# A change to a kernel

A Trainium2 kernel in raw Bass. Each change is traced through the code before it is run; then its result is given, and at the end why.

## The inputs

From the reference program:

~~~python
D_MODEL = 2048
BATCH = 1
SEQ = 512
DEPTH = 1
CHUNK = 64
Q_BLOCK = 128
HEAD_DIM = 128
N_FOX_HEADS = 8
N_SB_HEADS = 8
D_FOX = N_FOX_HEADS * HEAD_DIM
D_SB = N_SB_HEADS * HEAD_DIM
D_MIX = D_FOX + D_SB
D_IN = 4 * D_FOX + 3 * D_SB + N_FOX_HEADS
N_KEYS = 128
N_EXPERTS = N_KEYS * N_KEYS
PEER_HEADS = 8
PEER_TOPK = 16
PEER_DKEY = 256
PEER_HALF = PEER_DKEY // 2
PEER_TOK_BLOCK = 128
EPS = 1e-6
kernel_name = "fox_stickbreak_peer_hybrid_block"
_drawn_inputs = setup_inputs
def setup_inputs(seed: int = 0) -> dict:
    key = jax.random.key(seed)
    ks = jax.random.split(key, 14)
    f32 = jnp.float32
    nrm = lambda k, shape, scale: jax.random.normal(k, shape, f32) * scale
    return {
        "x": jax.random.normal(ks[0], (BATCH, SEQ, D_MODEL), f32),
        "attn_norm_g": 1.0 + nrm(ks[1], (DEPTH, D_MODEL), 0.02),
        "w_in": nrm(ks[2], (DEPTH, D_MODEL, D_IN), D_MODEL ** -0.5),
        "b_forget": 3.0 + nrm(ks[3], (DEPTH, N_FOX_HEADS), 0.5),
        "q_norm_g": 1.0 + nrm(ks[4], (DEPTH, HEAD_DIM), 0.02),
        "k_norm_g": 1.0 + nrm(ks[5], (DEPTH, HEAD_DIM), 0.02),
        "w_out": nrm(ks[6], (DEPTH, D_MIX, D_MODEL), D_MIX ** -0.5),
        "ffn_norm_g": 1.0 + nrm(ks[7], (DEPTH, D_MODEL), 0.02),
        "w_peer_q": nrm(ks[8], (DEPTH, D_MODEL, PEER_HEADS * PEER_DKEY), D_MODEL ** -0.5),
        "peer_sub_keys": nrm(ks[9], (DEPTH, PEER_HEADS, 2, N_KEYS, PEER_HALF), PEER_HALF ** -0.5),
        "peer_u": nrm(ks[10], (DEPTH, N_EXPERTS, D_MODEL), D_MODEL ** -0.5),
        "peer_v": nrm(ks[11], (DEPTH, N_EXPERTS, D_MODEL), PEER_HEADS ** -0.5),
    }
def setup_inputs(seed=0):
    import zlib
    import numpy as np
    out = dict(_drawn_inputs(seed))
    spreads = {}
    factors = {'q_norm_g': 7.606, 'k_norm_g': 6.608}
    for name, (base, spread) in spreads.items():
        noise = np.random.default_rng([zlib.crc32(name.encode()), seed]).standard_normal(out[name].shape)
        drawn = base * np.exp(spread * noise) if base else spread * noise
        out[name] = __import__('jax').numpy.asarray(drawn.astype(out[name].dtype))
    for name, factor in factors.items():
        out[name] = (out[name] * factor).astype(out[name].dtype)
    return out
~~~

## The kernel

This version passes the check below. Parts that the changes do not touch are left out, as marked.

~~~python
from contextlib import ExitStack
import concourse.bass as bass
from concourse import mybir
F32 = mybir.dt.float32
F32R = mybir.dt.float32r
BF16 = mybir.dt.bfloat16
U32 = mybir.dt.uint32
ALU = mybir.AluOpType
ACT = mybir.ActivationFunctionType
AX = mybir.AxisListType
P = 128
T = 512
# ... lines 13 to 17 left out
NSB = 8
HEADS = NFOX + NSB
PH = 8
TOPK = 16
NKEYS = 128
GRP = 4
NGRP = NKEYS // GRP
CH = D // 512
LAG = 17
DB = TB - 1
TD = DB * P
PT = 32
PB = 16
UT = TD - PT - PB
FULL = UT // 32
PQ = P // PT
# ... lines 34 to 58 stand in the diff
LOWEST = -3.0e38
MASKED = -1.0e30
N_V = 1
N_VEND = N_V + CH * (HEADS // 4)
N_FOX = N_VEND
N_SB = N_FOX + 3 * NFOX
N_OUT = N_SB + 2 * NSB
# ... lines 66 to 68 left out
OUT_LAST = [N_OUT + OUT_ORDER.index((_c, 3)) for _c in range(CH)]
N_PQ = N_OUT + CH * (HEADS // 4)
N_PRO = N_PQ + 2 * PH
N_MAIN = N_PRO + GRP * LAG
N_TAIL = N_MAIN + 2 * GRP * NMAIN
N_END = N_TAIL + GRP * LAG
# ... lines 75 to 81 stand in the diff
ROW_BUFS = 3
TURN_AHEAD = 3
FC = 40
TAIL_SETS = [(0,)] + [(_r, _r + 1) for _r in range(1, LAG, 2)]
SET_START = [sum(CH * len(_q) for _q in TAIL_SETS[:_n]) for _n in range(len(TAIL_SETS))]
TAIL_UNITS = [(_n, _c, _r) for _n, _q in enumerate(TAIL_SETS) for _c in range(CH) for _r in _q]
assert LAG % 2 == 1 and len(TAIL_UNITS) == GRP * LAG
SLOT_COUNTS = [GM - (_r % 5 == 4) for _r in range(NMAIN)]
_rest = SLOTS - sum(SLOT_COUNTS) - 1
# ... lines 91 to 96 left out
assert GROUP_SLOTS[-1].stop == SLOTS and max(SLOT_COUNTS) <= GM
V_ORDER = [0, *range(LAG, NGRP), *range(1, LAG)]
# ... lines 99 to 102 left out
for _j in range(TB):
# ... lines 104 to 107 left out
def build(nc, x, attn_g, w_f, w_in, b_forget, q_g, k_g, w_out, ffn_g, ffn_row, w_pq, sub_keys, u, v, u_rows,
          v_rows, out):
    ctx = ExitStack()
    with ctx:
        def sb(name, shape, dt=F32):
            return ctx.enter_context(nc.sbuf_tensor(name, shape, dt))
        def sem(name):
            return ctx.enter_context(nc.semaphore(name))
        gate_dram = nc.dram_tensor("gate_scratch", [NGRP, P, NGC, GRP * GT], F32, kind="Internal").ap()
        act_dram = nc.dram_tensor("act_scratch", [NKEYS, P, UT], F32, kind="Internal").ap()
        pair_dram = nc.dram_tensor("pair_scratch", [PB, D], F32, kind="Internal").ap()
        acc_dram = nc.dram_tensor("acc_scratch", [P, DB, D], F32, kind="Internal").ap()
        acc = sb("acc", [P, TB, D])
        mixed = acc[:].rearrange("p a b -> p (a b)")
        xh = sb("xh", [P, KC, T], F32R)
        xl = sb("xl", [P, KC, T], F32R)
        raw = [sb(f"raw{s}", [P, D]) for s in range(2)]
        wh = [sb(f"wh{s}", [P, D], F32R) for s in range(2)]
        wl = [sb(f"wl{s}", [P, D], F32R) for s in range(2)]
        gh = sb("gh", [P, GRP * TD], F32R)
        gl = sb("gl", [P, GRP * TD], F32R)
        ident = sb("ident", [P, P])
        ones = sb("ones", [P, P])
        iota128 = sb("iota128", [P, P])
        iota16 = sb("iota16", [P, TOPK])
        gains = sb("gains", [P, 2, KC])
        qk_gain = sb("qk_gain", [P, 3])
        bf = sb("bf", [PH, 1])
        eps = sb("eps", [P, 1])
        stat = sb("stat", [P, 16])
# ... lines 138 to 144 stand in the diff
        pair_x = acc[:, 0, :]
        pair_rows = [acc[:, 1 + b, :] for b in range(2)]
        squares = at(11408, 1024).bitcast(BF16)
        part = at(12000, TB * CH).rearrange("p (t c) -> p t c", t=TB)
# ... lines 149 to 154 left out
        zeros = at(o_, 512)
# ... lines 156 to 180 left out
        top_i = top_flat.bitcast(U32).rearrange("p (b h c k) -> p b h c k", b=TB, h=PH, c=2)
        idx_f = top_flat.rearrange("p (b h c k) -> p b h c k", b=TB, h=PH, c=2)
        best = at(6144, 512).rearrange("p (b h k) -> p b h k", b=TB, h=PH)
        weight = at(6144, 512).rearrange("p (r k) -> p r k", k=TOPK)
        pos_flat = at(6656, 512).bitcast(U32)
        pos = pos_flat.rearrange("p (b h k) -> p b h k", b=TB, h=PH)
        cand = at(7168, 1024).rearrange("p (b n) -> p b n", b=TB)
        pos2 = [at(7168 + 512 * c, 512).bitcast(U32) for c in range(2)]
        pos2f = [at(7168 + 512 * c, 512) for c in range(2)]
        slots = [at(4096 + 256 * q, 256).rearrange("p (a b) -> p a b", a=2) for q in range(3)]
        slots = [slots[0], slots[1], slots[2], slots[0]]
        slotT = [at(o, 384).rearrange("p (a b) -> p a b", a=3) for o in (6656, 8192)]
        gsum = at(4864, 2 * TB * PH)
        p_idx = at(4928, PN).bitcast(U32)
# ... lines 195 to 202 stand in the diff
        h_out = [at(9616 + D, UT), at(9616 + D + UT, UT)]
        hot_gate = [at(8592, 512), at(8592 + 512, 512)]
        rows_g = [at(0, D), at(D, D), at(4096 + 2 * GRP * TD, D)]
        dots = at(9216, 2 * GM)
        h_grp = at(4096, GRP * TD)
        g_grp = at(4096 + GRP * TD, GRP * TD)
        psum = ctx.enter_context(nc.psum_tensor("bank", [P, 8 * 512], F32))
        banks = [psum[:, 512 * b:512 * b + 512] for b in range(8)]
        gemm_bank = [banks[4], banks[5]]
        main_bank = [banks[4], banks[3]]
        TURN_BANKS = [banks[b] for b in (6, 7, 0, 1, 2, 3)]
        CHUNK_BANKS = [[banks[6], banks[7], banks[4], banks[5]], banks[0:4]]
        V_BANKS = [banks[0:4], banks[4:8], banks[0:4], [banks[6], banks[7], banks[0], banks[1]]]
        GATE_BANKS = [banks[6], banks[7], banks[3], banks[1]]
# ... lines 217 to 222 stand in the diff
        act_groups = act_dram.rearrange("(g e) p t -> g p e t", e=GRP)
        x_loaded = [sem(f"x_loaded{tb}") for tb in range(TB)]
        gain_loaded = sem("gain_loaded")
        const_loaded = sem("const_loaded")
        const_base = sem("const_base")
# ... lines 228 to 282 left out
        slots_turned = sem("slots_turned")
        slotT_done = sem("slotT_done")
        hot_done = sem("hot_done")
# ... lines 286 to 291 stand in the diff
        h_done = sem("h_done")
        h_stored = [sem(f"h_stored{s}") for s in range(2)]
        grp_loaded = sem("grp_loaded")
# ... lines 295 to 300 left out
        chosen_done = sem("chosen_done")
# ... lines 302 to 318 left out
        gwt_done = sem("gwt_done")
# ... lines 320 to 326 left out
        def load(sp, k, src, i=0, stride=0):
# ... lines 328 to 381 left out
        def add_chunk(dve, k, done, c, set_, i=0, stride=0, dstride=0):
            for tb, bank in enumerate(set_):
# ... lines 384 to 389 left out
                nc.vector.tensor_tensor(dst, bank[:], dst, ALU.add).then_inc(chunk_out, 1)
        def add_sets(dve, k, c):
            dve.wait_ge(unit_done, k + 1)
            dst = acc[:, 0:DB, c * 512:(c + 1) * 512]
            nc.vector.tensor_tensor(dst, dense_sum[c % 2], dst, ALU.add).then_inc(chunk_out, DB)
# ... lines 395 to 445 left out
        def scale_rows(dve, z, tb, cols=slice(0, D)):
            dve.wait_ge(inv_done, TB * z + tb + 1)
            nc.vector.tensor_scalar(rows[tb][:, cols], acc[:, tb, cols], stat[:, 8 + tb:9 + tb], None,
                                    ALU.mult).then_inc(row_scaled, 1)
# ... lines 450 to 459 left out
        def tail_weights(buf, r, j=None):
            q = (r + 1) // 2
            first = 8 * (q % 2) + 4 * (r - TAIL_SETS[q][0])
            if j is None:
                return buf[:, first:first + GRP, 0:TD].rearrange("p e (c t) -> p e c t", t=GT)
            return buf[:, first + j, 0:TD]
# ... lines 466 to 474 left out
        def mixed_at(h):
            if isinstance(h, int):
                return mixed[:, h * T:(h + 1) * T]
            return mixed[:, bass.ds(h * T, T)]
        @block.sync
        def _(sp):
            for tb in range(TB):
                sp.dma_start(acc[:, tb, :], x[tb * P:(tb + 1) * P, :]).then_inc(x_loaded[tb], 16)
            sp.dma_start(raw[0][:, 0:KC * PH], w_f).then_inc(raw_loaded[0], 16)
            sp.dma_start(gains[:, 0, :], attn_g).then_inc(const_loaded, 16)
            sp.dma_start(gains[:, 1, :], ffn_g).then_inc(const_loaded, 16)
# ... lines 486 to 496 stand in the diff
            for n in range(3):
                load(sp, N_OUT + n, w_out[n])
            for tb in range(DB):
                load_x(tb)
            for n in (3, 4):
                load(sp, N_OUT + n, w_out[n])
            load(sp, N_OUT + 5, w_out[5])
            load_x(DB)
            sp.dma_start(x_tok, ffn_row.partition_broadcast(P)).then_inc(gain_loaded, 16)
# ... lines 506 to 511 stand in the diff
            sp.wait_ge(chunk_out, 8 + 16)
            sp.dma_start(acc_dram, acc[:, 0:DB, :]).then_inc(acc_stored, 16)
            sp.wait_ge(xl_done, 32)
# ... lines 515 to 518 left out
            for q in range(PQ):
                sp.dma_start(pair_x[q * PT:(q + 1) * PT], rows[DB - 1][P - PT:P]).then_inc(pair_ready, 16)
            sp.dma_start(pair_dram, rows[DB - 1][P - PT - PB:P - PT]).then_inc(side_stored, 16)
            with sp.Fori(1, (2 * PH - 2) // 2) as i:
                for k in (2, 3):
                    load(sp, N_PQ + k, w_pq[i * 2 + k], i, 2)
            load(sp, N_PRO, u[0])
            load(sp, N_PRO + 1, u[1])
            def store_h(et, m, slot, i=0, ms=0):
                evacuated(sp, m, i, ms)
                sp.dma_start(act_dram[et], h_out[slot]).then_inc(h_stored[slot], 16)
            sp.sem_inc(gate_stored, 16)
            for s in range(2):
                sp.sem_inc(h_stored[s], 16)
            for k in range(N_PROUNITS - 1):
                load(sp, N_PRO + k + 2, u[k + 2])
                if k:
                    store_h(k - 1, M_PRO + k - 1, (k - 1) % 2)
                if k == 9:
                    sp.wait_ge(all_chosen, 1)
                    for q in range(QB):
                        sp.dma_start(pb_idx[q * PB:(q + 1) * PB],
                                     p_all[P - PT - PB:P - PT, q * NB:(q + 1) * NB]).then_inc(side_chosen, 16)
                if k == DOT_UNITS[PN - 1] + 1:
                    sp.wait_ge(pair_used, PN)
                    sp.wait_ge(side_stored, 16)
                    for q in range(QB):
                        sp.dma_start(pair_x[q * PB:(q + 1) * PB], pair_dram).then_inc(side_ready, 16)
                if k == DOT_UNITS[-1] + 3:
                    sp.wait_ge(pair_act, 2)
                    sp.wait_ge(side_one, 1)
                    for q in range(QB):
                        sp.dma_start(p_h[P - PT - PB:P - PT, q * NB:(q + 1) * NB],
                                     pb_dots[q * PB:(q + 1) * PB]).then_inc(side_back, 16)
# ... lines 553 to 562 stand in the diff
                    sp.wait_ge(h_stored[s], V_ORDER[r] * 32 + 48)
                sp.dma_start(h_grp.rearrange("p (e t) -> p e t", e=GRP)[:, :, 0:UT],
# ... lines 565 to 571 stand in the diff
            load_gates(V_ORDER[0])
            for k in (N_PROUNITS - 2, N_PROUNITS - 1):
                store_h(k, M_PRO + k, k % 2)
            def main_sp(g, v_units, v_next, last):
                for k in range(8):
                    kk = k + 2
                    if kk < 4:
                        src = u[g * 4 + (GRP * LAG + kk)]
                    elif kk < 8:
                        src = v[v_units + (kk - 4)]
                    elif not last:
                        src = u[g * 4 + (GRP * (LAG + 1) + kk - 8)]
# ... lines 584 to 590 left out
            with sp.Fori(1, NMAIN - 1) as g:
# ... lines 592 to 615 left out
            sp.wait_ge(gather_used, 2 * SLOTS)
# ... lines 617 to 623 left out
        def _(pool):
# ... lines 625 to 629 left out
            nc.gpsimd.memset(minus, -1.0)
            nc.gpsimd.memset(zeros, 0.0).then_inc(const_base, 1)
            pool.wait_ge(const_base, 1)
            nc.gpsimd.iota(iota128[:], [[1, P]], base=0, channel_multiplier=0,
# ... lines 634 to 639 stand in the diff
                                    base=0, pattern=[[1, P]], channel_multiplier=-1)
            nc.gpsimd.affine_select(out=sb_mask, in_=fox_mask, compare_op=ALU.is_gt, fill=MASKED,
                                    base=0, pattern=[[1, P]], channel_multiplier=-1)
            nc.gpsimd.affine_select(out=ident[:], in_=ident[:], compare_op=ALU.not_equal, fill=1.0,
                                    base=0, pattern=[[-1, P]], channel_multiplier=1).then_inc(const_base, 1)
            pool.wait_ge(const_base, 2)
            nc.gpsimd.affine_select(out=fox_mask, in_=fox_mask, compare_op=ALU.is_ge, fill=MASKED,
                                    base=0, pattern=[[-1, P]], channel_multiplier=1)
# ... lines 648 to 650 left out
            nc.gpsimd.tensor_copy(cl, zeros[0:96 + PH])
            nc.gpsimd.tensor_copy(cr, zeros[0:96 + PH]).then_inc(const_base, 1)
            pool.wait_ge(const_base, 3)
            for q in (32, 96):
                nc.gpsimd.tensor_copy(cl[q:q + PH], minus[q:q + PH]).then_inc(decay_ready, 1)
            for q in (0, 64):
                nc.gpsimd.tensor_scalar(cr[q:q + PH], minus[q:q + PH], -1.0, None,
                                        ALU.mult).then_inc(decay_ready, 1)
# ... lines 659 to 664 left out
            with pool.Fori(0, (N_PQ - 1) // 2) as i:
# ... lines 666 to 668 left out
            pool.wait_ge(last_scaled, 2)
            split_lo(pool, N_PQ + 1)
            with pool.Fori(0, (LO_DVE - N_PQ - 2) // 2) as i:
                split_lo(pool, N_PQ + 2, i, 2)
# ... lines 673 to 678 stand in the diff
                if j == PN:
                    pool.wait_ge(side_chosen, 16 * QB)
                mine = p_idx[:, j:j + 1] if j < PN else pb_idx[:, j - PN:j - PN + 1]
                nc.gpsimd.indirect_dma_start(
# ... lines 683 to 689 stand in the diff
            def gather(table, slot, n):
                if n >= ROW_BUFS:
                    pool.wait_ge(gather_used, n - ROW_BUFS + 1)
                nc.gpsimd.indirect_dma_start(
                    out=rows_g[n % ROW_BUFS], out_offset=None, in_=table,
                    in_offset=bass.IndirectOffsetOnAxis(ap=g_idx[:, slot:slot + 1], axis=0)
                ).then_inc(gathered[n % ROW_BUFS], 16)
            for r in range(len(GROUP_SLOTS)):
                for j, slot in enumerate(GROUP_SLOTS[r]):
                    gather(u_rows, slot, turn_of(r, j, False))
                for j, slot in enumerate(GROUP_SLOTS[r]):
                    gather(v_rows, slot, turn_of(r, j, True))
        @block.scalar
        def _(act):
            act.wait_ge(const_base, 1)
# ... lines 705 to 709 left out
            for n, tb in enumerate(SQ_ACT):
# ... lines 711 to 812 left out
            act.wait_ge(unit_done, N_OUT)
# ... lines 814 to 864 left out
            def gelu_act(k, m, slot, et, i=0, ks=0, ets=0):
                act.wait_ge(unit_done, k + 1 + ks * i)
                act.wait_ge(h_stored[slot], 16 + 8 * (et - slot) + 8 * ets * i)
                nc.scalar.activation(h_out[slot], gemm_bank[m % 2][:, 0:UT], ACT.Gelu).then_inc(freed[m % 2], 1)
            def rows_act(b):
# ... lines 870 to 876 left out
                for n in range(4 * (b % 32), 4 * (b % 32) + 4):
                    dst = hot_gate[b % 2][:, n % 4 * P:n % 4 * P + P]
                    act.wait_ge(diff_step, 4 * ACT_ROWS.index(b) + n % 4 + 1)
# ... lines 880 to 882 left out
            for k in range(N_PROUNITS):
# ... lines 884 to 889 left out
                if k == DOT_UNITS[-1] + 1:
                    act.wait_ge(pair_used, PN + NB)
                    nc.scalar.activation(p_dots, p_dots, ACT.Gelu).then_inc(pair_act, 1)
                    nc.scalar.activation(pb_dots, pb_dots, ACT.Gelu).then_inc(pair_act, 1)
                if GATE_STEP * (k + 1 - GATE_FROM) in ACT_ROWS:
                    rows_act(GATE_STEP * (k + 1 - GATE_FROM))
                if GATE_FROM < k <= GATE_FROM + GATE_UNITS:
                    for b in range(GATE_STEP * (k - 1 - GATE_FROM), GATE_STEP * (k - GATE_FROM)):
                        if b % 8 == 0:
                            act.wait_ge(gate_stored, 16 * (b // 8 + 1))
                        act.wait_ge(gate_done, b + 3)
                        nc.scalar.activation(
                            gate_piece.rearrange("p (i t) -> p t i", t=GT)[:, 4 * (b % 8):4 * (b % 8) + 4],
                            GATE_BANKS[b % 4][:].rearrange("p (t i) -> p t i", t=4),
                            ACT.Copy).then_inc(gate_out, 1)
# ... lines 905 to 948 left out
        def _(dve):
            dve.wait_ge(const_ready, 1)
            def lo(k):
                dve.wait_ge(hi_done, k + 1)
                nc.vector.tensor_tensor(wl[k % 2][:], raw[k % 2][:], wh[k % 2][:].bitcast(F32),
                                        ALU.subtract).then_inc(lo_done, 1)
            nc.vector.tensor_copy(wh[0][:, 0:512], zeros).then_inc(forget_step, 1)
            nc.vector.tensor_copy(wh[0][:, 512:KC * FC], zeros[:, 0:KC * FC - 512]).then_inc(forget_step, 1)
# ... lines 957 to 981 left out
            def prob_dve(p):
# ... lines 983 to 986 left out
                for i in range(TB):
                    dve.wait_ge(rsum_inv, p * 4 + i + 1)
                    nc.vector.tensor_scalar(fox_at(prob, i), fox_at(prob, i), fox_stat[:, 8 + i:9 + i],
                                            None, ALU.mult).then_inc(prob_done, 1)
            def turned_dve(p):
                for j in range(TB):
                    dve.wait_ge(pt_done, p * 4 + j + 1)
                    nc.vector.tensor_copy(col_at(probT, j), banks[j][:, 0:(TB - j) * P]).then_inc(pt_out, 1)
            def gate_dve(p):
                evacuated(dve, N_FOX + 3 * p + 2 - M_SHIFT)
                nc.vector.tensor_scalar(gT, gT, 1.0, None, ALU.add).then_inc(gate_step, 1)
# ... lines 998 to 1001 left out
                nc.vector.tensor_tensor(mixed_at(p), banks[6][:], gT, ALU.mult).then_inc(mixed_done, 1)
            def decay_dve(h):
# ... lines 1004 to 1008 left out
                nc.vector.tensor_scalar(cr[96:96 + PH], csum, pick, None, ALU.mult).then_inc(c_ready, 1)
            def rms_dve(h):
# ... lines 1011 to 1013 left out
                for c, (buf, src, dst) in enumerate(((q_sq, q_raw, qn), (k_sq, k_raw, kn))):
                    dve.wait_ge(rinv_done, h * 2 + c + 1)
                    nc.vector.scalar_tensor_tensor(out=dst, in0=src, scalar=qk_gain[:, 2 - c:3 - c], in1=buf,
                                                   op0=ALU.mult, op1=ALU.mult).then_inc(qk_normed, 1)
            def forget_dve():
# ... lines 1019 to 1021 left out
                nc.vector.tensor_tensor(ftmp, gemm_bank[0][0:PH, :], ftmp, ALU.add).then_inc(forget_step, 1)
                dve.wait_ge(forget_step, 4)
                nc.vector.tensor_scalar(flog, ftmp, bf[:, 0:1], None, ALU.add).then_inc(freed[0], 1)
# ... lines 1025 to 1029 left out
                nc.vector.tensor_tensor_scan(csum, cr[0:PH].bitcast(F32), flog, 0.0, ALU.mult,
                                             ALU.add).then_inc(csum_done, 1)
# ... lines 1032 to 1061 left out
            def softplus_dve(s):
                dve.wait_ge(ln_step, s * 2 + 2)
                for j in range(TB):
                    nc.vector.scalar_tensor_tensor(out=col_at(sp_, j), in0=banks[j][:, 0:(TB - j) * P],
                                                   scalar=0.0, in1=col_at(prob, j), op0=ALU.max,
                                                   op1=ALU.add).then_inc(sp_done, 1)
                    dve.wait_ge(sp_done, s * 8 + 2 * j + 1)
                    diag = col_at(sp_, j)[:, 0:P]
                    nc.vector.tensor_tensor(diag, diag, strict, ALU.mult).then_inc(sp_done, 1)
# ... lines 1071 to 1111 left out
            def add_last(tb):
# ... lines 1113 to 1117 left out
                nc.vector.tensor_tensor(dst, CHUNK_BANKS[1][tb][:], dst, ALU.add).then_inc(chunk_out, 1)
            def sum_of(tb):
                dve.wait_ge(sumsq_done, len(SQ_ACT) + TB * (CH - 1) + tb + 1)
                nc.vector.tensor_reduce(stat[:, tb:tb + 1], part[:, tb], AX.X, ALU.add).then_inc(sumsq_total, 1)
# ... lines 1122 to 1139 left out
            nc.vector.tensor_tensor(rows[DB - 1][P // 2:P], rows[DB - 1][P // 2:P], x_tok[P // 2:P],
                                    ALU.mult).then_inc(pair_scaled, 1)
            dve.wait_ge(pair_scaled, 1)
            nc.vector.tensor_tensor(x_tok, rows[DB], x_tok, ALU.mult).then_inc(xtok_done, 1)
            dve.wait_ge(xtok_done, 1)
            nc.vector.memset(stat[:, 13:14], 0.0).then_inc(gate_out, len(GATE_BANKS))
# ... lines 1146 to 1172 left out
            def second_pick(h):
# ... lines 1174 to 1179 left out
                for r in range(2):
# ... lines 1181 to 1184 left out
                    for tb in range(TB):
                        last = nc.vector.max_index(pos[:, tb, h, e], best[:, tb, h, e], cand[:, tb])
                    picked(last)
                    if r == 0:
                        for tb in range(TB):
                            last = nc.vector.match_replace(cand[:, tb], best[:, tb, h, e], cand[:, tb], LOWEST)
# ... lines 1191 to 1199 left out
            nc.vector.tensor_tensor(weight, weight, gsum[:, 0:TB * PH].unsqueeze(2).broadcast_to(
                [P, TB * PH, TOPK]), ALU.subtract).then_inc(diff_done, 1)
            nc.vector.tensor_scalar(pos2[0], pos_flat, 4, None, ALU.logical_shift_right)
            nc.vector.tensor_scalar(pos2[1], pos_flat, 15, None, ALU.bitwise_and)
            picked(nc.vector.tensor_copy(top_flat, top_flat.bitcast(U32)))
            nc.vector.tensor_copy(pos2f[0], pos2[0])
            picked(nc.vector.tensor_copy(pos2f[1], pos2[1]))
            def lookup(t, c, half):
# ... lines 1208 to 1215 stand in the diff
                picked(nc.vector.tensor_tensor(
                    look4, look4.bitcast(F32),
                    idx_f[:, t, 4 * half:4 * half + 4, c, :].unsqueeze(2).broadcast_to([P, PH // 2, TOPK, TOPK]),
                    ALU.mult))
# ... lines 1220 to 1225 stand in the diff
                                      ).then_inc(slotT_done, 1)
                dve.wait_ge(slotT_done, t + 1)
            def hot(b):
                turned_slots = slotT[b // 32 % 2]
                n0 = 4 * (b % 32)
                dve.wait_ge(gate_done, b + 1)
                last = nc.vector.tensor_tensor(
                    gh[:, (b % 2) * 512:(b % 2) * 512 + 512].rearrange("p (t n) -> p t n", t=4),
                    iota128[:].unsqueeze(1).broadcast_to([P, 4, NKEYS]),
                    turned_slots[:, 1, n0:n0 + 4].unsqueeze(2).broadcast_to([P, 4, NKEYS]), ALU.is_equal)
                if n0 == 0:
                    t = b // 32
                    if t:
                        dve.wait_ge(row_done, len([a for a in ACT_ROWS if a < b]))
                    nc.vector.tensor_scalar(minus_g, turned_slots[:, 2, :], -1.0, None,
                                            ALU.mult).then_inc(minus_done, 1)
                if b in ACT_ROWS:
                    dve.wait_ge(minus_done, b // 32 + 1)
                for n in range(n0, n0 + 4) if b not in ACT_ROWS else ():
                    last = nc.vector.tensor_scalar(hot_gate[b % 2][:, (n - n0) * P:(n - n0 + 1) * P], iota128[:],
                                                   turned_slots[:, 0, n:n + 1], turned_slots[:, 2, n:n + 1],
                                                   ALU.is_equal, ALU.mult)
                    if b % 4 == 0 and n == n0:
                        last.then_inc(row_done, 1)
                last.then_inc(hot_done, 1)
            dve.wait_ge(lo_done, LO_DVE)
            def pair_index():
                chosen = slots[DB - 1][P - PT:P]
                for q in range(PQ):
                    nc.vector.scalar_tensor_tensor(
                        out=p_idx[q * PT:(q + 1) * PT], in0=chosen[:, 0, q * PN:(q + 1) * PN], scalar=float(NKEYS),
                        in1=chosen[:, 1, q * PN:(q + 1) * PN], op0=ALU.mult, op1=ALU.add).then_inc(pair_chosen, 1)
                chosen = slots[DB - 1][P // 2:P]
                nc.vector.scalar_tensor_tensor(
                    out=p_all[P // 2:P], in0=chosen[:, 0, :], scalar=float(NKEYS), in1=chosen[:, 1, :],
                    op0=ALU.mult, op1=ALU.add).then_inc(all_chosen, 1)
            def pair_dot(j):
                dve.wait_ge(pair_gathered[j % 2], 16 * (j // 2 + 1))
                if j == PN:
                    dve.wait_ge(side_ready, 16 * QB)
                nc.vector.tensor_tensor_reduce(out=pair_rows[j % 2], in0=pair_rows[j % 2], in1=pair_x, scale=1.0,
                                               scalar=0.0, op0=ALU.mult, op1=ALU.add,
                                               accum_out=p_dots[:, j:j + 1] if j < PN else pb_dots[:, j - PN:j - PN + 1]
                                               ).then_inc(pair_used, 1)
            def pair_weights():
                dve.wait_ge(side_one, 1)
                dve.wait_ge(pair_act, 2)
                for q in range(PQ):
                    nc.vector.tensor_copy(p_h[P - PT:P, q * PN:(q + 1) * PN],
                                          p_dots[q * PT:(q + 1) * PT]).then_inc(pair_step, 1)
                dve.wait_ge(pair_step, PQ)
                dve.wait_ge(side_back, 16 * QB)
# ... lines 1278 to 1295 stand in the diff
            picked(nc.vector.tensor_reduce(gsum[:, 0:TB * PH], weight, AX.X, ALU.add))
            picked(nc.vector.reciprocal(gsum[:, TB * PH:2 * TB * PH], gsum[:, 0:TB * PH]))
            picked(nc.vector.tensor_tensor(weight, weight, gsum[:, TB * PH:2 * TB * PH].unsqueeze(2).broadcast_to(
# ... lines 1299 to 1323 stand in the diff
                if k == 20:
                    dve.wait_ge(side_chosen, 16 * QB)
# ... lines 1326 to 1338 stand in the diff
                                                   op1=ALU.add).then_inc(chosen_done, 1)
                if k == GATE_FROM + GATE_UNITS:
                    nc.vector.memset(stat[:, 15:16], 0.0).then_inc(choice_done, 1)
            def gate_mult(g):
# ... lines 1343 to 1345 left out
                for j in range(GRP) if 1 <= g <= NMAIN else ():
                    evacuated(dve, M_MAIN + GRP * (g - 1) + j)
                nc.vector.tensor_tensor(gated, acts_by_chunk, gated, ALU.mult).then_inc(w_gated, 1)
            def gate_rest(g, hi, lo):
                dve.wait_ge(w_hi, g + 1)
                nc.vector.tensor_tensor(lo, gated, hi.bitcast(F32), ALU.subtract).then_inc(w_lo, 1)
            def dot(r, j):
# ... lines 1353 to 1355 left out
                nc.vector.tensor_tensor_reduce(out=rows_g[b], in0=rows_g[b], in1=x_tok, scale=1.0,
                                               scalar=0.0, op0=ALU.mult, op1=ALU.add,
                                               accum_out=dots[:, j:j + 1]).then_inc(gather_used, 1)
            def coefs(r):
# ... lines 1360 to 1362 left out
                nc.vector.tensor_tensor(dots[:, GM:GM + ns], dots[:, 0:ns], g_wt[:, slots_r.start:slots_r.stop],
                                        ALU.mult).then_inc(coef_done, 1)
            def add_row(r, j):
# ... lines 1366 to 1372 left out
                nc.vector.scalar_tensor_tensor(out=acc[:, DB, :], in0=rows_g[b],
                                               scalar=dots[:, GM + j:GM + j + 1], in1=acc[:, DB, :],
                                               op0=ALU.mult, op1=ALU.add).then_inc(gather_used, 1)
            dve.wait_ge(chosen_done, 1)
            dve.wait_ge(gwt_done, 1)
# ... lines 1378 to 1514 left out
        def _(pe):
            pe.wait_ge(const_ready, 1)
            norm_gemm(pe, 0, 0, 0)
            def sumsq_pe(h):
                if h == 0:
                    pe.wait_ge(v_out, CH * TB)
                for c, buf in enumerate((q_sq, k_sq)):
# ... lines 1522 to 1524 left out
                    nc.tensor.matmul(banks[c][:], ones[:], buf, start=True, stop=True).then_inc(ss_done, 1)
# ... lines 1526 to 1628 left out
            def first_rows(e):
                if e == 2 and e not in waited:
                    waited.add(e)
                    pe.wait_ge(mix_lo, 2)
                return xh[:, e, :]
            for n, (c, q) in enumerate(OUT_ORDER):
# ... lines 1635 to 1639 left out
                chunk_unit(pe, N_OUT + n, CHUNK_BANKS[c % 2], q == 0, q == 3,
                           first_rows if n == 0 else lambda e: xh[:, 4 * q + e, :],
                           lambda e: xl[:, 4 * q + e, :], lambda tb: chunk_free(c, tb), each=True, by_block=q == 3)
            def score_pe(j, i=0):
# ... lines 1644 to 1646 left out
                for tb in range(TB):
                    n = i * 2 + j
                    mm = nc.tensor.matmul(banks[b][:, tb * P:(tb + 1) * P], qp[b][:, tb * P:(tb + 1) * P],
# ... lines 1650 to 1656 left out
                gemm(pe, N_PQ + 2 + j, M_PQ + 2 + j)
            with pe.Fori(1, PH - 1) as i:
                for j in range(2):
                    score_pe(j, i)
# ... lines 1661 to 1670 stand in the diff
                                         best[:, t].rearrange("p h k -> p (h k)"))):
                    mm = nc.tensor.transpose(banks[0][:, a * P:(a + 1) * P], src, ident[:])
# ... lines 1673 to 1679 stand in the diff
                pe.wait_ge(hot_done, i * (4 * GATE_STEP) + b + 1)
                if b % 4 == 0:
                    pe.wait_ge(row_done, i * GATE_STEP + b // 4 + 1)
                pe.wait_ge(gate_out, i * (4 * GATE_STEP) + b + 1)
                for n in range(4):
                    mm = nc.tensor.matmul(GATE_BANKS[b % 4][:, n * P:(n + 1) * P],
                                          gh[:, (b % 2) * 512 + n * P:(b % 2) * 512 + (n + 1) * P].bitcast(F32),
# ... lines 1687 to 1694 stand in the diff
                    def between(part):
# ... lines 1696 to 1716 stand in the diff
            with pe.Fori(0, NMAIN) as g:
                for k in range(GRP):
                    gemm(pe, N_MAIN + k, M_MAIN + k, g, 8, 4, UT, pair=main_bank)
                pe.wait_ge(w_lo, g + 1)
                for c in range(CH):
                    v_chunk(N_MAIN + GRP + c, c, c, lambda e: gh[:, e * TD:(e + 1) * TD],
                            lambda e: gl[:, e * TD:(e + 1) * TD], g, 8, 4)
            for n, (q, c, r) in enumerate(TAIL_UNITS):
# ... lines 1725 to 1728 left out
                chunk_unit(pe, N_TAIL + n, DENSE_BANKS[c % 2], r == members[0], r == members[-1],
                           lambda e: tail_weights(xh, r, e), lambda e: tail_weights(xl, r, e),
                           lambda tb: pe.wait_ge(chunk_out, 19 + 3 * d + tb),
                           each=n == GRP * LAG - 1, by_block=n == GRP * LAG - 1)
# ... lines 1733 to 1785 left out
~~~

## The check

Each version is built for the chip and then run in the instruction-level simulator with its race detector on. The run must end, and the outputs must be finite and agree with the reference within bounds. A version can fail by a data race, a semaphore race, a deadlock, NaN or inf, wrong values, a read of memory that it has not written, or a refusal by the build. The simulator fills memory that was never written with NaN and refuses most reads of bytes that still belong to an earlier tile.

## Change 1, to the kernel above

~~~diff
--- before.py
+++ after.py
@@ -34,25 +34,28 @@
 NMAIN = NGRP - LAG
 GT = 32
 NGC = TD // GT
-GATE_FROM = 16
+GATE_BLOCKS = (1, 2)
+BATCHES = 32 * len(GATE_BLOCKS)
+GATE_FROM = 32
 GATE_STEP = 2
-GATE_UNITS = DB * 32 // GATE_STEP
+GATE_UNITS = BATCHES // GATE_STEP
 GATE_PARTS = (2, 5)
 LOOK_ORDER = (2, 0, 1, 3)
-LOOK_AT = {1: GATE_FROM, 3: GATE_FROM + 38}
-TURN_AT = (13, GATE_FROM + 12, GATE_FROM + 28)
-PAIR_TURN = GATE_FROM + 40
+LOOK_AT = {0: 8, 1: 24, 3: 56}
+TURN_AT = (29, 31)
+PAIR_TURN = GATE_FROM + 24
 GM = 6
 SLOTS = PH * TOPK
 PN = SLOTS // PQ
-ACT_ROWS = [_b for _b in range(0, (TD - PT - PB) // 4, 2 * GATE_STEP)]
+ACT_ROWS = [_b for _b in range(0, BATCHES - (PT + PB) // 4, 2 * GATE_STEP)]
 assert GATE_STEP == 2
 QB = P // PB
 NB = SLOTS // QB
-DOT_UNITS = sorted([8, 9, 11, 12, 13, 14, 15] + list(range(20, 39)) + list(range(21, 38, 3)) +
-                   list(range(40, 52)) + list(range(42, 52, 3)))
-assert len(DOT_UNITS) == PN + NB and DOT_UNITS[PN - 1] == 38 and DOT_UNITS[PN] == 40
-assert GATE_FROM == 16 and UT % 16 == 0 and FULL == UT // GT and PAIR_TURN < GATE_FROM + (SLOTS - PB - PT) // 4 + 32
+DOT_UNITS = sorted([9, 11] + list(range(12, 24)) + [12, 14, 15, 17, 18, 20, 21, 23] + [24, 26] +
+                   2 * list(range(28, 32)) + [_k for _k in range(33, 52) if _k not in (36, 41, 46)])
+assert len(DOT_UNITS) == PN + NB and DOT_UNITS[PN - 1] == 31 and DOT_UNITS[PN] == 33
+assert UT % 16 == 0 and PAIR_TURN + 3 <= GATE_FROM + (BATCHES - (PB + PT) // 4) // GATE_STEP + 1
+FILL = P // GT * GRP * GT
 EPS = 1e-6
 SQ_ACT = (0, 2, 3)
 SCALE = float(HD) ** -0.5
@@ -75,7 +78,7 @@
 N_PROUNITS = GRP * LAG
 LO_DVE = N_PRO + 4
 assert N_PQ % 2 == 1 and (LO_DVE - N_PQ) % 2 == 0
-assert GATE_STEP * GATE_UNITS == DB * 32 and GATE_FROM + GATE_UNITS < N_PROUNITS - 2
+assert GATE_STEP * GATE_UNITS == BATCHES and GATE_FROM + GATE_UNITS < N_PROUNITS - 2
 M_PQ = N_OUT - M_SHIFT
 M_PRO = M_PQ + 2 * PH
 M_MAIN = M_PRO + GRP * LAG
@@ -138,7 +141,10 @@
         warm = sb("warm", [P, 1])
         g_idx = sb("g_idx", [P, SLOTS], U32)
         g_wt = sb("g_wt", [P, SLOTS])
-        arena = sb("arena", [P, 12432])
+        token_of = sb("token_of", [P, 1])
+        place_of = sb("place_of", [P, 1])
+        quarter = sb("quarter", [P, 2], U32)
+        arena = sb("arena", [P, 12512])
         def at(o, n, parts=P):
             return arena[0:parts, o:o + n]
         rows = [at(D * o, D) for o in (0, 1, 3, 2)]
@@ -195,8 +201,12 @@
         p_dots = at(4960, PN)
         p_h = at(4992, SLOTS)
         p_all = at(4992, SLOTS).bitcast(U32)
-        pb_idx = at(12432 - 2 * NB, NB).bitcast(U32)
-        pb_dots = at(12432 - NB, NB)
+        where = at(12336, P).bitcast(U32)
+        pb_idx = at(12464, NB).bitcast(U32)
+        pb_dots = at(12464 + NB, NB)
+        expert_u = at(0, P).bitcast(U32)
+        expert_m = at(P, P).bitcast(U32)
+        partial = at(2 * P, P)
         look = gl[:, 0:1024]
         minus_g = at(7040, P)
         gate_piece = at(0, NKEYS * GT)
@@ -217,6 +227,7 @@
         DENSE_BANKS = [banks[5:8], banks[0:3]]
         dense_sum = [psum[:, 512 * b:512 * (b + DB)].rearrange("p (t n) -> p t n", t=DB) for b in (5, 0)]
         gate_groups = gate_dram.rearrange("g p c n -> g p (c n)")
+        gate_cells = gate_dram.rearrange("g p c (n o) -> (g p c n) o", o=1)
         gate_chunks = gate_dram.rearrange("g p c n -> c p g n")
         acts_by_chunk = h_grp.rearrange("p (e c t) -> p e c t", e=GRP, t=GT)
         gated = g_grp.rearrange("p (c e t) -> p e c t", e=GRP, t=GT)
@@ -286,6 +297,10 @@
         minus_done = sem("minus_done")
         diff_step = sem("diff_step")
         row_done = sem("row_done")
+        gates_zeroed = sem("gates_zeroed")
+        place_step = sem("place_step")
+        placed = sem("placed")
+        scattered = sem("scattered")
         gate_done = sem("gate_done")
         gate_out = sem("gate_out")
         gate_stored = sem("gate_stored")
@@ -486,11 +501,15 @@
             sp.dma_start(qk_gain[:, 0:1], q_g).then_inc(const_loaded, 16)
             sp.dma_start(qk_gain[:, 1:2], k_g).then_inc(const_loaded, 16)
             sp.dma_start(bf[:], b_forget).then_inc(const_loaded, 16)
+            def zero_gates(g):
+                sp.dma_start(gate_groups[g][:, 0:FILL], zeros).then_inc(gates_zeroed, 16)
+            sp.wait_ge(const_base, 1)
             for n in (1, 2):
                 load(sp, n, w_in[n - 1])
             with sp.Fori(0, (N_OUT - 3) // 2) as i:
                 for k in (3, 4):
                     load(sp, k, w_in[i * 2 + k - 1], i, 2)
+                zero_gates(i)
             def load_x(tb):
                 sp.wait_ge(mix_lo, tb + 2)
                 sp.dma_start(acc[:, tb, :], x[tb * P:(tb + 1) * P, :]).then_inc(x_loaded[tb], 16)
@@ -506,6 +525,7 @@
             with sp.Fori(0, 5) as i:
                 for k in (6, 7):
                     load(sp, N_OUT + k, w_out[i * 2 + k], i, 2)
+                zero_gates(i + (N_OUT - 3) // 2)
             load(sp, N_PQ, w_pq[0])
             load(sp, N_PQ + 1, w_pq[1])
             load(sp, N_PQ + 2, w_pq[2])
@@ -553,10 +573,10 @@
                 if k == DOT_UNITS[-1] + 5:
                     sp.wait_ge(pair_used, PN + NB)
                     sp.dma_start(acc[:, 0:DB, :], acc_dram).then_inc(acc_back, 16)
-                for q in range(NGC):
+                for q in range(BATCHES // 8):
                     if k == GATE_FROM + 1 + (8 * q + 7) // GATE_STEP:
                         sp.wait_ge(gate_out, 8 * q + 8 + len(GATE_BANKS))
-                        sp.dma_start(gate_chunks[q], gate_piece.rearrange("p (g n) -> p g n", g=NGRP)
+                        sp.dma_start(gate_chunks[GATE_BLOCKS[0] * P // GT + q], gate_piece.rearrange("p (g n) -> p g n", g=NGRP)
                                      ).then_inc(gate_stored, 16)
             def load_acts(r):
                 for s in range(2):
@@ -565,7 +585,8 @@
                              act_groups[V_ORDER[r]]).then_inc(grp_loaded, 16)
             def load_gates(group):
                 sp.dma_start(g_grp, gate_groups[group]).then_inc(grp_loaded, 16)
-            sp.wait_ge(gate_stored, 16 * NGC + 16)
+            sp.wait_ge(gate_stored, 16 * (BATCHES // 8) + 16)
+            sp.wait_ge(scattered, 16 * SLOTS)
             sp.wait_ge(choice_done, 1)
             load(sp, N_MAIN + 1, u[N_PROUNITS + 1])
             load_acts(0)
@@ -634,6 +655,9 @@
                            allow_small_or_imprecise_dtypes=True)
             nc.gpsimd.iota(iota16[:], [[1, TOPK]], base=0, channel_multiplier=0,
                            allow_small_or_imprecise_dtypes=True)
+            nc.gpsimd.iota(token_of[:], [[0, 1]], base=0, channel_multiplier=1,
+                           allow_small_or_imprecise_dtypes=True)
+            nc.gpsimd.iota(quarter[:, 0:1], [[0, 1]], base=0, channel_multiplier=1)
             nc.gpsimd.affine_select(out=neg_tri, in_=neg_ones, compare_op=ALU.is_ge, fill=0.0,
                                     base=0, pattern=[[-1, P]], channel_multiplier=1)
             nc.gpsimd.affine_select(out=strict, in_=ones[:], compare_op=ALU.is_gt, fill=0.0,
@@ -673,6 +697,20 @@
                 split_lo(pool, N_PQ + 3, i, 2)
             pool.wait_ge(acc_stored, 16)
             pool.wait_ge(pair_chosen, PQ)
+            def scatter_gate(j):
+                if j == 0:
+                    pool.wait_ge(gates_zeroed, 16 * NGRP)
+                    pool.wait_ge(placed, 1)
+                    pool.wait_ge(gwt_done, 1)
+                elif j % TOPK == 0:
+                    pool.wait_ge(scattered, 16 * j)
+                nc.gpsimd.indirect_dma_start(
+                    out=gate_cells, out_offset=bass.IndirectOffsetOnAxis(ap=where[:, j:j + 1], axis=0),
+                    in_=best[:, 0].rearrange("p h k -> p (h k)")[:, j:j + 1], in_offset=None,
+                    compute_op=ALU.add).then_inc(scattered, 16)
+            behind = [0] * 3 + [1 + _j % 2 for _j in range(3, PN)]
+            behind += [(SLOTS - sum(behind)) // NB + (_j < (SLOTS - sum(behind)) % NB) for _j in range(NB)]
+            assert sum(behind) == SLOTS
             for j in range(PN + NB):
                 if j >= 2:
                     pool.wait_ge(pair_used, j - 1)
@@ -683,7 +721,10 @@
                     out=pair_rows[j % 2], out_offset=None, in_=u_rows,
                     in_offset=bass.IndirectOffsetOnAxis(ap=mine, axis=0)
                 ).then_inc(pair_gathered[j % 2], 16)
-            pool.wait_ge(gate_stored, 16 * NGC + 16)
+                for slot in range(sum(behind[:j]), sum(behind[:j + 1])):
+                    scatter_gate(slot)
+            pool.wait_ge(scattered, 16 * SLOTS)
+            pool.wait_ge(gate_stored, 16 * (BATCHES // 8) + 16)
             pool.wait_ge(choice_done, 1)
             nc.gpsimd.memset(h_grp.rearrange("p (e t) -> p e t", e=GRP)[:, :, UT:TD], 1.0).then_inc(ones_set, 1)
             pool.wait_ge(chosen_done, 1)
@@ -1208,8 +1249,6 @@
                 s0 = t * P + 64 * half
                 look3 = look.rearrange("p (s j) -> p s j", j=TOPK)
                 look4 = look.rearrange("p (h k j) -> p h k j", h=PH // 2, k=TOPK)
-                if t == DB:
-                    dve.wait_ge(slots_turned, 1)
                 picked(nc.vector.tensor_tensor(
                     look3, pos2f[c][:, s0:s0 + 64].unsqueeze(2).broadcast_to([P, 64, TOPK]),
                     iota16[:].unsqueeze(1).broadcast_to([P, 64, TOPK]), ALU.is_equal))
@@ -1220,6 +1259,17 @@
                 nc.vector.tensor_reduce(slots[t][:, c, 64 * half:64 * half + 64], look3.bitcast(F32), AX.X,
                                         ALU.add).then_inc(slots_done, 1)
                 dve.wait_ge(slots_done, 4 * LOOK_ORDER.index(t) + 2 * c + half + 1)
+            def place():
+                nc.vector.tensor_copy(expert_u, slots[0][:, 0, :]).then_inc(place_step, 1)
+                nc.vector.tensor_scalar(partial, slots[0][:, 1, :], float(NGC * GRP * GT), place_of[:],
+                                        ALU.mult, ALU.add).then_inc(place_step, 1)
+                dve.wait_ge(place_step, 4)
+                nc.vector.tensor_scalar(expert_m, expert_u, GRP - 1, None, ALU.bitwise_and).then_inc(place_step, 1)
+                nc.vector.scalar_tensor_tensor(out=partial, in0=slots[0][:, 0, :], scalar=float(P * NGC * GT),
+                                               in1=partial, op0=ALU.mult, op1=ALU.add).then_inc(place_step, 1)
+                dve.wait_ge(place_step, 6)
+                nc.vector.scalar_tensor_tensor(out=where, in0=expert_m, scalar=float(GT - P * NGC * GT),
+                                               in1=partial, op0=ALU.mult, op1=ALU.add).then_inc(placed, 1)
             def take_slots(t):
                 dve.wait_ge(slots_turned, t + 1)
                 nc.vector.tensor_copy(slotT[t % 2].rearrange("p a b -> p (a b)"), banks[0][:, 0:3 * P]
@@ -1278,18 +1328,18 @@
                 mine = best[P // 2:P, DB - 1].rearrange("p h k -> p (h k)")
                 nc.vector.tensor_tensor(mine, mine, p_h[P // 2:P], ALU.mult).then_inc(pair_done, 1)
             def take_pair():
-                dve.wait_ge(slots_turned, DB + 1)
-                nc.vector.tensor_copy(slotT[(DB - 1) % 2][:, 2, P - PT - PB:P], banks[0][:, 3 * P - PT - PB:3 * P]
+                dve.wait_ge(slots_turned, len(GATE_BLOCKS) + 1)
+                nc.vector.tensor_copy(slotT[1][:, 2, P - PT - PB:P], banks[0][:, 3 * P - PT - PB:3 * P]
                                       ).then_inc(slotT_done, 1)
-                dve.wait_ge(slotT_done, DB + 1)
-            lo(N_PRO + 4)
-            lookup(2, 0, 0)
-            lo(N_PRO + 5)
-            lookup(2, 0, 1)
-            lo(N_PRO + 6)
-            lookup(2, 1, 0)
-            lo(N_PRO + 7)
-            lookup(2, 1, 1)
+                dve.wait_ge(slotT_done, len(GATE_BLOCKS) + 1)
+            nc.vector.tensor_scalar(quarter[:, 1:2], quarter[:, 0:1], 5, None,
+                                    ALU.logical_shift_right).then_inc(place_step, 1)
+            dve.wait_ge(place_step, 1)
+            nc.vector.scalar_tensor_tensor(out=place_of[:], in0=quarter[:, 1:2], scalar=float(GRP * GT - GT),
+                                           in1=token_of[:], op0=ALU.mult, op1=ALU.add).then_inc(place_step, 1)
+            for n in range(4):
+                lo(N_PRO + 4 + n)
+                lookup(2, n // 2, n % 2)
             pair_index()
             lo(N_PRO + 8)
             dve.wait_ge(gexp_done, 1)
@@ -1299,25 +1349,16 @@
                 [P, TB * PH, TOPK]), ALU.mult))
             nc.vector.tensor_copy(g_wt[:].rearrange("p (h k) -> p h k", h=PH), best[:, DB]).then_inc(gwt_done, 1)
             dve.wait_ge(pair_ready, 16 * PQ)
-            for k in range(8, GATE_FROM):
-                lo(N_PRO + k + 1)
-                if k < 12:
-                    lookup(0, (k - 8) // 2, (k - 8) % 2)
-                if k == TURN_AT[0]:
-                    take_slots(0)
-                for j, at_unit in enumerate(DOT_UNITS):
-                    if at_unit == k:
-                        pair_dot(j)
-            hot(0)
-            hot(1)
-            for k in range(GATE_FROM, N_PROUNITS):
+            for k in range(8, N_PROUNITS):
                 ahead = GATE_STEP * (k - GATE_FROM) + 2
                 lo(N_PRO + k + 1)
-                if ahead < DB * 32:
+                if 0 <= ahead < BATCHES:
                     hot(ahead)
-                for t in (1, DB):
+                for t in LOOK_AT:
                     if LOOK_AT[t] <= k < LOOK_AT[t] + 4:
                         lookup(t, (k - LOOK_AT[t]) // 2, (k - LOOK_AT[t]) % 2)
+                if k == LOOK_AT[0] + 3:
+                    place()
                 for j, at_unit in enumerate(DOT_UNITS):
                     if at_unit == k:
                         pair_dot(j)
@@ -1326,13 +1367,13 @@
                     nc.vector.memset(p_h[P // 2:P - PT], 1.0).then_inc(side_one, 1)
                 if k == DOT_UNITS[-1] + 3:
                     pair_weights()
-                if ahead + 1 < DB * 32:
-                    hot(ahead + 1)
-                for t in range(1, DB):
-                    if k == TURN_AT[t]:
-                        take_slots(t)
+                for n, at_unit in enumerate(TURN_AT):
+                    if at_unit == k:
+                        take_slots(n)
                 if k == PAIR_TURN:
                     take_pair()
+                if 0 <= ahead + 1 < BATCHES:
+                    hot(ahead + 1)
                 if k == LOOK_AT[DB] + 4:
                     nc.vector.scalar_tensor_tensor(out=g_idx[:], in0=slots[DB][:, 0, :], scalar=float(NKEYS),
                                                    in1=slots[DB][:, 1, :], op0=ALU.mult,
@@ -1661,10 +1702,11 @@
                     gemm(pe, N_PQ + 2 + j, M_PQ + 2 + j, i, 2, 2)
             score_pe(0, PH - 1)
             score_pe(1, PH - 1)
-            def turn_slots(t):
+            def turn_slots(n):
+                t = GATE_BLOCKS[n]
                 pe.wait_ge(slots_done, 4 * LOOK_ORDER.index(t) + 4)
-                if t:
-                    pe.wait_ge(slotT_done, t)
+                if n:
+                    pe.wait_ge(slotT_done, n)
                 else:
                     pe.wait_ge(gwt_done, 1)
                 for a, src in enumerate((slots[t][:, 0, :], slots[t][:, 1, :],
@@ -1673,7 +1715,7 @@
                 mm.then_inc(slots_turned, 1)
             def turn_pair():
                 pe.wait_ge(pair_done, 1)
-                pe.wait_ge(slotT_done, DB)
+                pe.wait_ge(slotT_done, len(GATE_BLOCKS))
                 nc.tensor.transpose(banks[0][:, 2 * P:3 * P], best[:, DB - 1].rearrange("p h k -> p (h k)"),
                                     ident[:]).then_inc(slots_turned, 1)
             def gate_batch(b, i):
@@ -1687,8 +1729,9 @@
                                           hot_gate[b % 2][:, n * P:(n + 1) * P], start=True, stop=True)
                 mm.then_inc(gate_done, 1)
             for k in range(GATE_FROM):
-                if k == TURN_AT[0]:
-                    turn_slots(0)
+                for n, at_unit in enumerate(TURN_AT):
+                    if k == at_unit:
+                        turn_slots(n)
                 gemm(pe, N_PRO + k, M_PRO + k, width=UT)
             def gate_units(i):
                 for r in range(4):
@@ -1696,21 +1739,14 @@
                         if part in GATE_PARTS:
                             gate_batch(GATE_STEP * r + GATE_PARTS.index(part), i)
                     gemm(pe, N_PRO + GATE_FROM + r, M_PRO + GATE_FROM + r, i, 4, 4, UT, between)
-            turn_iters = [(TURN_AT[t] - GATE_FROM) // 4 for t in (1, 2)]
-            with pe.Fori(0, turn_iters[0]) as i:
-                gate_units(i)
-            turn_slots(1)
-            with pe.Fori(turn_iters[0], turn_iters[1]) as i:
-                gate_units(i)
-            turn_slots(2)
-            with pe.Fori(turn_iters[1], (PAIR_TURN - GATE_FROM) // 4) as i:
+            with pe.Fori(0, (PAIR_TURN - GATE_FROM) // 4) as i:
                 gate_units(i)
             turn_pair()
             with pe.Fori((PAIR_TURN - GATE_FROM) // 4, GATE_UNITS // 4) as i:
                 gate_units(i)
             for k in range(GATE_FROM + GATE_UNITS, N_PROUNITS):
                 gemm(pe, N_PRO + k, M_PRO + k, width=UT)
-            pe.wait_ge(gate_out, DB * 32 + len(GATE_BANKS))
+            pe.wait_ge(gate_out, BATCHES + len(GATE_BANKS))
             def v_chunk(k, d, c, a_hi, a_lo, i, stride, dstride):
                 chunk_unit(pe, k, DENSE_BANKS[c % 2], True, True, a_hi, a_lo,
                            lambda tb: pe.wait_ge(chunk_out, 19 + 3 * d + tb + 3 * dstride * i), i, stride)
~~~

### Trace

1. Hunks in order.
- Constants: batches now cover blocks 1 and 2 only (BATCHES 64, GATE_FROM 32, GATE_UNITS 32); LOOK_AT, TURN_AT, ACT_ROWS and DOT_UNITS move; FILL is new.
- Buffers: `token_of`, `place_of`, `quarter`; arena 12432 to 12512; `where`, `pb_idx`, `pb_dots`, `expert_u`, `expert_m`, `partial`, `gate_cells`.
- Semaphores: `gates_zeroed`, `place_step`, `placed`, `scattered`.
- Sync: `zero_gates` in two loops; gate stores shifted by four chunks; a wait on `scattered`.
- GpSimd: two iotas; `scatter_gate` between the gathers.
- Vector: `place()`, one merged loop, reordered `hot`, `take_slots`, `take_pair`; a `slots_turned` wait removed.
- TensorE: two slot turns in the unrolled part, two `Fori` loops.

2. Space. In bytes per partition: arena 50048, acc 32768, xh and xl 65536, raw/wh/wl 49152, gh and gl 12288, three 128-wide constants 1536. iota16, gains and stat give 256; qk_gain, bf, eps and warm 24; g_idx and g_wt 1024; the new three 16. The sum is 212648 against about 208 KiB usable. Rounding the seven smallest tensors to 32 bytes gives 212832. It fits on those figures, though a coarser alignment of the builder is not printed.

3. New arena ranges. UT = 384-32-16 = 336, so `h_out` ends at 9616+2048+672 = 12336, where `where` begins. `where` ends at 12464; NB = 16, so `pb_idx` and `pb_dots` end at 12496. `squares` reaches 12432, but belongs to a norm phase long before unit 11. No overlap in the prologue.

4. Are the addresses right? NGC = 12. Flat cell = g·196608 + b·1536 + c·128 + e·32 + t. `place_of` = token + 96·(token>>5) = 128c + t. `partial` adds 1536·b and 49152·a with a = 4g+e; `expert_m` times (32-49152) turns e·49152 into e·32. The largest value is below 6291456, under 2^24, so fp32 is exact. The formula is right.

5. `place_step`. Quarter shift 1, `place_of` 2, the first two ops of `place()` 3 and 4, `place_step, 4`; then 5 and 6, `place_step, 6`; then `placed`. `lookup(0)` finishes at unit 11 before `place()` in the loop body. The iotas stand beside `iota16`, before the `affine_select` that raises `const_base`; the line that raises `const_ready` is left out.

6. Scratch at 0..384. `gate_piece` covers it. ScalarE's first gate copy waits on `gate_done`, which follows `hot_done` from a later `hot(0)`, so that chain separates the two uses. Rows and score buffers there belong to the finished query phase.

7. Accumulating scatters. Could two in-flight adds meet on one cell? The Trainium skill says an accumulating DMA reads and writes later with nothing held between. Each DMA has one index per token, and token cells differ. Sixteen columns of one head are distinct experts per token. A repeat needs another head, and `pool.wait_ge(scattered, 16 * j)` at `j % TOPK == 0` then requires the full count of everything issued. Those waits are total counts, so early partial increments cannot satisfy them.

8. Zeroing. (57-3)//2 = 27 trips plus 5 gives 32 = NGRP, matching `16 * NGRP`. FILL = 512 covers chunks 0..3, exactly block 0. Stores go to chunks 4+q, q 0..7, thus 4..11; all twelve are written and the two writers are disjoint. Sync waits `scattered, 16 * SLOTS` before `load_gates`.

9. Does `zeros` stay zero until trip 32? It is `at(o_, 512)`, with `o_` set in lines left out. Five zeroings follow the load of `x_tok`, whose place is also unprinted, though `h_out` at 9616+D suggests 9616..11664. If `zeros` lay there, block 0 would start from gain values, with a race. No printed line decides it, so this remains a risk and not a finding.

10. Scatter sources. `gwt_done` follows the final `weight` multiply, so `best[:,0]` is normalised; slotT starts at 6656, beyond 6272. `g_grp` (5632..7168) is loaded only after the `scattered` wait.

11. Does the interleaving block? `behind` sums 44 over j<32 and 84 over the rest, 128. Scatter 0 follows gather 3, which needs dots 0 and 1; those are at units 9 and 11, the latter after `place()`. So `placed` is always reachable, and besides it and `gwt_done` the scatters wait only on DMAs.

12. Dots. The list counts 2+12+8+2+8 = 32, then 16; entry 31 is unit 31 and entry 32 is unit 33. Sync rewrites `pair_x` at its unit 32 after `pair_used` 32; dot 32 waits `side_ready`. Sync needs only unit 31 evacuated there, and ScalarE's `rows_act(0)` at unit 31 needs `hot(0)`, issued by VectorE in unit 31. No cycle.

13. Turns. Block 1 lookup ends at unit 27 (slots_done 12); TensorE turns it at 29, VectorE takes it at 29. Block 2 waits `slotT_done, 1` at 31. `hot(0)` runs at unit 31 with slotT[0] loaded, `hot(32)` at 47 with slotT[1]. The removed wait protected slots[0], shared with slots[3]; its only remaining reader, `place()`, runs on VectorE with completion carried through later step waits, and `lookup(3)` starts at 56.

14. Pair turn. `pair_weights` runs at 54, TensorE turns before unit 56, VectorE takes at 56. Batch 52, the first with the corrected weights, is `ahead` at unit 57; `hot(51)` is now after `take_pair` and reads other columns. ACT_ROWS ends at 48. The last gate store falls at unit 64, within Sync's 0..66; `gate_stored` totals 16+128, as waited.

15. Operands: U32 bitwise ops with immediates, fp32 arithmetic with U32 output, and accumulate on the GpSimd queue are forms the Trainium skill permits.

16. Weighing. No printed line fails. The riskiest new access is the accumulating scatter into `gate_cells`, closed by the `j % TOPK` wait and the `gates_zeroed` wait; the lifetime of `zeros` is the open doubt, followed by how the detector treats overlapping indirect writes. The forecast is a pass, with moderate confidence.

Verdict before the run: it passes the check (chance of passing: 64 in 100).

### Result

The version passed the check.

## Why change 1 passed

A near version failed with a data race:

~~~text
RaceCondition: Single-core race (core 0)
WRITE(arena) without proper synchronization with prior op READ(arena) which is DVE instruction #1468, but this WRITE is only synchronized with DVE instructions through #1467. The current op is SDMA packets on HWDGE queue of SP (qSPDynamicHW) engines 0,1,2,3,4,5,6,7,8,9,10,11,12,13,14,15 (#311 on engine 0).
[cut]
~~~

From that version to this one:

~~~diff
--- before.py
+++ after.py
@@ -42,5 +42,5 @@
 GATE_PARTS = (2, 5)
 LOOK_ORDER = (2, 0, 1, 3)
-LOOK_AT = {0: 8, 1: 24, 3: 62}
+LOOK_AT = {0: 8, 1: 24, 3: 56}
 TURN_AT = (29, 31)
 PAIR_TURN = GATE_FROM + 24
~~~

The place most easily broken is the reuse of `slots[0]`. `slots[3]` is the same 256 columns from 4096, and `h_grp` also starts at 4096, so `load_acts(0)` overwrites it by DMA. Sync first passes `sp.wait_ge(choice_done, 1)`, raised by VectorE at `k == GATE_FROM + GATE_UNITS`, unit 64. That covers only VectorE reads issued before it.

Here `LOOK_AT` 3: 56 puts `lookup(3)` at units 56 to 59 and the `g_idx` read of `slots[DB]` at unit 60, four units ahead of the signal. With 62, the lookup runs at 62 to 65 and the read at unit 66, after the signal.

The message fits: an SP-queue DMA write to `arena` is ordered through DVE #1467 but not the read #1468. Likely #1467 is `lo(N_PRO + 67)`, first in unit 66, ordered through the raw-buffer wait of `load(sp, N_MAIN + 1, ...)`, whose body is left out; no other printed VectorE op lies between it and the `g_idx` instruction, likely #1468. The message names neither.

The deciding rule is from the code: the last read of an overlaid buffer must precede the signal that releases it. The Trainium skill adds that engines synchronize only through semaphores.

On a chip. No chip run of this version is shown, and a pass in the simulator leaves that open.

The trace in hindsight. The forecast was right, but no step decided the real risk. Step 13 says "`lookup(3)` starts at 56" and stops there; the `g_idx` read at unit 60 against `choice_done` at unit 64 is never compared, though step 10 checks the neighbouring `g_grp` load.

One false number: step 4, "The largest value is below 6291456". Before the correction `partial` can reach 127·49152 + 127·1536 + 415 = 6437791; it is still under 2^24, so exactness stands.

The other counts recompute. Step 9 left the lifetime of `zeros` open on unprinted lines, and step 2 the allocator's alignment; the pass settles both for the build and checker. Step 3's phase argument for `squares` also rested partly on unprinted lines.

To carry over. When a change moves work within a loop that also raises a release semaphore, compare the unit of the last read of each overlaid buffer with the unit of the signal on which the DMA that overwrites it waits.
